# A change to a kernel

A Trainium2 kernel in raw Bass. Each change is traced through the code before it is run; then its result is given, and at the end why.

## The inputs

From the reference program:

~~~python
D_MODEL = 1024
BATCH = 1
SEQ = 512
DEPTH = 2
PLE_DIM = 256
HEAD_DIM = 64
CHUNK = 128
A_HEADS = 4
A_WIDTH = A_HEADS * HEAD_DIM
B_HEADS = 6
B_WIDTH = B_HEADS * HEAD_DIM
RET_THETA = 10000.0
C_HEADS = 6
C_KV_HEADS = 2
C_GROUP = C_HEADS // C_KV_HEADS
C_WIDTH = C_HEADS * HEAD_DIM
C_KV_WIDTH = C_KV_HEADS * HEAD_DIM
WINDOW = 128
ROPE_THETA = 500000.0
ROPE_DIM = HEAD_DIM // 4
MIX_WIDTH = A_WIDTH + B_WIDTH + C_WIDTH
IN_SIZES = (A_WIDTH, A_WIDTH, B_WIDTH, B_WIDTH, B_WIDTH, B_WIDTH, C_WIDTH, C_KV_WIDTH, C_KV_WIDTH)
IN_WIDTH = 2 * A_WIDTH + 4 * B_WIDTH + C_WIDTH + 2 * C_KV_WIDTH
D_FF = ((8 * D_MODEL + 3 * 256 - 1) // (3 * 256)) * 256
EPS = 1e-6
NEG_INF = -1e30
kernel_name = 'hymba_style_gmlp_retention_swa_hybrid'
_drawn_inputs = setup_inputs
def setup_inputs(seed: int = 0) -> dict:
    key = jax.random.key(seed)
    ks = jax.random.split(key, 19)
    f32 = jnp.float32
    def nrm(k, shape, scale):
        return jax.random.normal(k, shape, f32) * scale
    def gain(k, shape):
        return 1.0 + 0.1 * jax.random.normal(k, shape, f32)
    return {
        'x': nrm(ks[0], (BATCH, SEQ, D_MODEL), 1.0),
        'p': nrm(ks[1], (DEPTH, BATCH, SEQ, PLE_DIM), 1.0),
        'norm_mix_pre': gain(ks[2], (DEPTH, D_MODEL)),
        'w_in': nrm(ks[3], (DEPTH, D_MODEL, IN_WIDTH), D_MODEL ** -0.5),
        'gmlp_ln_w': gain(ks[4], (DEPTH, A_WIDTH)),
        'gmlp_ln_b': nrm(ks[5], (DEPTH, A_WIDTH), 0.02),
        'gmlp_ws': nrm(ks[6], (DEPTH, A_HEADS, CHUNK, CHUNK), CHUNK ** -0.5),
        'gmlp_bs': 1.0 + nrm(ks[7], (DEPTH, A_HEADS, CHUNK), 0.1),
        'ret_gn_w': gain(ks[8], (DEPTH, B_WIDTH)),
        'attn_sinks': nrm(ks[9], (DEPTH, C_HEADS), 0.5),
        'w_out': nrm(ks[10], (DEPTH, MIX_WIDTH, D_MODEL), MIX_WIDTH ** -0.5),
        'norm_mix_post': gain(ks[11], (DEPTH, D_MODEL)),
        'norm_ffn_pre': gain(ks[12], (DEPTH, D_MODEL)),
        'w_ffn_in': nrm(ks[13], (DEPTH, D_MODEL, 2 * D_FF), D_MODEL ** -0.5),
        'w_ffn_out': nrm(ks[14], (DEPTH, D_FF, D_MODEL), D_FF ** -0.5),
        'norm_ffn_post': gain(ks[15], (DEPTH, D_MODEL)),
        'w_ple_gate': nrm(ks[16], (DEPTH, D_MODEL, D_MODEL), D_MODEL ** -0.5),
        'w_ple_proj': nrm(ks[17], (DEPTH, PLE_DIM, D_MODEL), PLE_DIM ** -0.5),
        'ple_norm': gain(ks[18], (DEPTH, D_MODEL)),
    }
def setup_inputs(seed=0):
    import zlib
    import numpy as np
    out = dict(_drawn_inputs(seed))
    spreads = {}
    factors = {'gmlp_ln_b': 6.022, 'attn_sinks': 3.251}
    for name, (base, spread) in spreads.items():
        noise = np.random.default_rng([zlib.crc32(name.encode()), seed]).standard_normal(out[name].shape)
        drawn = base * np.exp(spread * noise) if base else spread * noise
        out[name] = jnp.asarray(drawn.astype(out[name].dtype))
    for name, factor in factors.items():
        out[name] = (out[name] * factor).astype(out[name].dtype)
    return out
~~~

## The kernel

This version passes the check below. Parts that the changes do not touch are left out, as marked.

~~~python
import numpy as np
import concourse.bass as bass
from concourse import mybir
F32 = mybir.dt.float32
F32R = mybir.dt.float32r
BF16 = mybir.dt.bfloat16
I32 = mybir.dt.int32
ALU = mybir.AluOpType
ACT = mybir.ActivationFunctionType
AX = mybir.AxisListType
P = 128
D = 1024
S = 512
TILES = S // P
KD = D // P
HD = 64
# ... lines 17 to 52 left out
SIDX = {s: i for i, s in enumerate(STRIPS)}
# ... lines 54 to 59 left out
    layer, s = divmod(g, NS)
# ... lines 61 to 71 left out
LEFT = {1: "A11", 2: "A12", 3: "S4", 4: "A22", 5: "S1", 6: "S2", 7: "S3"}
# ... lines 73 to 75 left out
GRIGHT = {1: "B11", 2: "B21", 3: "B22", 4: "T4", 5: "T1", 6: "T2", 7: "T3"}
# ... lines 77 to 97 left out
def plan_schedule(depth):
# ... lines 99 to 102 left out
    layer = 0
    def add(*e, lay=None):
        ev.append((layer if lay is None else lay, e))
# ... lines 106 to 131 left out
    for layer in range(depth):
# ... lines 133 to 162 left out
        add("hi", SIDX[f[2]])
# ... lines 164 to 167 left out
        add("lo", SIDX[f[2]])
# ... lines 169 to 231 left out
        add("glo", "T2")
        add("prod", 1)
        add("ghi", "B22")
        add("glo", "B22")
        add("keep", 1)
        add("ghi", "S4")
        add("glo", "S4")
        add("prod", 5)
        add("post", "ple", 3)
        add("ghi", "T3")
        add("glo", "T3")
        add("keep", 5)
        add("ghi", "S3")
        add("ghi", "B21")
        add("prod", 6)
        add("keep", 6)
        add("glo", "S3")
        nxt = layer + 1
        add("gsum", "T4")
        add("ghi", "T4")
        add("prod", 3)
        add("glo", "B21")
        add("comb", 3)
        add("sig", 3)
        add("prod", 7)
        add("glo", "T4")
# ... lines 258 to 273 stand in the diff
        add("sig", 4, 0)
        add("gated", 4, 0)
        add("prod", 4, 1)
        if nxt < depth:
            add("T", "mix", 1, lay=nxt)
        add("sig", 4, 1)
        add("gated", 4, 1)
        if nxt < depth:
            add("conv", SIDX[ins[1]], lay=nxt)
            mm(ins[0], 0, nxt)
            add("T", "mix", 2, lay=nxt)
            add("pre", "mix", 2, lay=nxt)
            mm(ins[0], 1, nxt)
            add("T", "mix", 3, lay=nxt)
            add("pre", "mix", 3, lay=nxt)
            add("conv", SIDX[ins[2]], lay=nxt)
            mm(ins[0], 2, nxt)
            mm(ins[1], 0, nxt)
            mm(ins[1], 1, nxt)
            mm(ins[0], 3, nxt)
            add("conv", SIDX[ins[0]] + SLOTS, lay=nxt)
    return ev
ACT_EVAC = ["ckv", "cq", "bv", "a", "bg"]
DVE_EVAC = ["bk", "bq"]
POSTS = ["mix", "ffn", "ple"]
TSTAGES = ["mix", "ffn", "gate"]
def small_tables():
    f = np.float32
    pos = np.arange(S, dtype=f)
# ... lines 303 to 312 left out
    ages = np.arange(S).reshape(TILES, P).T[:, :, None] + 1.0
# ... lines 314 to 324 left out
def build_trunk(nc, depth, x_in, p_t, pre_mix, w_in, ln_w, ln_b, ws_t, bs_t, gn_w, sinks, w_out,
# ... lines 326 to 331 left out
    x = place("x", [P, TILES, D], F32, 0)
    h_hi = place("h_hi", [P, KD, S], F32R, 16)
    h_lo = place("h_lo", [P, KD, S], F32R, 32)
    T_hi = place("T_hi", [P, 4, 4, S // 2], F32R, 48)
    T_lo = place("T_lo", [P, 4, 4, S // 2], F32R, 64)
    mid_T = place("mid_T", [P, FCH - 12, S], F32R, 48)
    mid = place("mid", [P, FCH, S], F32, 80)
    mid_lo = place("mid_lo", [P, FCH, S], F32R, 80)
    T_sum = place("T_sum", [P, 4, 4, S // 2], F32, 64)
    ext_sum = place("ext_sum", [P, 3 * 512], F32, 130)
    h_raw = place("h_raw", [P, 2, 4, S // 2], F32, 116)
# ... lines 343 to 352 left out
    post_w = place("post_w", [P, D], F32, 196)
# ... lines 354 to 361 left out
    silu_g = place("silu_g", [P, S], F32, 205.75)
    y_hi = place("y_hi", [P, KD, S], F32R, 48)
    still = place("still", [P, 512], BF16, 48)
    y_lo = place("y_lo", [P, KD, S], F32R, 64)
# ... lines 366 to 383 left out
    cT = place("cT", [P, 4, S], F32, 123.5)
# ... lines 385 to 391 left out
    upds = {"mix": place("upd", [P, D], F32, 92), "ffn": place("upd_f", [P, D], F32, 128)}
    xn = [place(f"xn{i}", [P, D], F32, 96 + 4 * i) for i in range(2)]
    junk = place("junk", [P, D], BF16, 104)
    junk_f = place("junk_f", [P, D], BF16, 132)
    pre_w = place("pre_w", [P, D], F32, 106)
    ple_n = place("ple_n", [P, TILES, D], F32, 64)
# ... lines 398 to 411 left out
    junk_m = place("junk_m", [P, D], BF16, 56)
    ple_w = place("ple_w", [P, D], F32, 60)
    p_raw = place("p_raw", [P, 2, S], F32, 68)
    p_hi = place("p_hi", [P, 2, S], F32R, 72)
    p_lo = place("p_lo", [P, 2, S], F32R, 76)
# ... lines 417 to 449 left out
    banks = [nc.alloc_psum_tensor(f"bank{i}", [P, 512], F32) for i in range(8)]
    sems = {}
    def sem(name):
        sems[name] = nc.alloc_semaphore(name)
        return sems[name]
# ... lines 455 to 466 left out
    stored = sem("stored")
# ... lines 468 to 481 left out
    ple_ready = sem("ple_ready")
# ... lines 483 to 537 left out
    st_lo = sem("st_lo")
    st_one = sem("st_one")
    st_two = sem("st_two")
    st_five = sem("st_five")
    st_v = sem("st_v")
    st_c12 = sem("st_c12")
    st_c22 = sem("st_c22")
    st_silu1 = sem("st_silu1")
    st_silu2 = sem("st_silu2")
    st_mid1 = sem("st_mid1")
    st_mid2 = sem("st_mid2")
    mid_hi_ready = sem("mid_hi_ready")
    mid_lo_ready = sem("mid_lo_ready")
    p_hi_ready = sem("p_hi_ready")
    p_lo_ready = sem("p_lo_ready")
    last_x = sem("last_x")
    gw_loaded = [sem(f"gw_loaded{i}") for i in range(2)]
    h_copied = sem("h_copied")
    g_sum = sem("g_sum")
    g_hi = sem("g_hi")
    g_lo = sem("g_lo")
    g_mm = sem("g_mm")
    g_kept = [sem(f"g_kept{p}") for p in GATE[:3]]
    g_c12 = sem("g_c12")
    g_c22 = sem("g_c22")
# ... lines 563 to 568 stand in the diff
    schedule = plan_schedule(depth)
    order_mm = {(layer, *e[1:]): i for i, (layer, e) in enumerate(
        [entry for entry in schedule if entry[1][0] == "mm"])}
    last_use = {layer * NS + SIDX[strip]: i for (layer, strip, _), i in order_mm.items()}
    order_yT = []
    for layer, e in schedule:
        if e[0] in ("swa_yT", "ret_yT", "gmlp_yT"):
            order_yT += [(layer, e)] * (2 if e[0] == "gmlp_yT" else 1)
    def y_count(layer, e):
        return len(order_yT) - order_yT[::-1].index((layer, e))
    order_T = [(layer, *e[1:]) for layer, e in schedule if e[0] == "T"]
    def t_count(layer, stage, m, half=1):
        return 2 * order_T.index((layer, stage, m)) + half + 1
    order_h = [(*t, half) for t in order_T for half in range(2) if t[1] != "gate" or t[2] < 2 or half]
    def h_count(layer, stage, m, half=1):
        return order_h.index((layer, stage, m, half)) + 1
    order_sum = [(layer, e[1]) for layer, e in schedule if e[0] == "gsum"]
    order_hi, order_lo = ([(layer, e[1]) for layer, e in schedule if e[0] == kind] for kind in ("ghi", "glo"))
    def sum_count(layer, name):
        return order_sum.index((layer, name)) + 1
    def hi_count(layer, name):
        return order_hi.index((layer, name)) + 1
    def lo_count(layer, name):
        return order_lo.index((layer, name)) + 1
    def g_count(layer, p, t=1):
        return 2 * (layer * len(GATE) + GATE.index(p)) + t + 1
# ... lines 595 to 599 left out
    def right(layer, name):
# ... lines 601 to 603 left out
        if name == "T2":
            hi, lo = four(w_hi[a]), four(w_lo[b])
            return [(hi[:, 2 * i:2 * i + 2, :], t2_sum[i][:], lo[:, 2 * i:2 * i + 2, :]) for i in range(2)]
# ... lines 607 to 612 left out
    def right_at(layer, name, k):
        parts = right(layer, name)
        hi, _, lo = parts[k // 2] if name == "T2" else parts[0]
        k = k % 2 if name == "T2" else k
        return hi[:, k, :], lo[:, k, :]
    def sums(name):
        place_of, half = {"S1": (raw_b, 1), "S2": (raw_a, 0), "S3": (raw_b, 0), "S4": (raw_a, 1)}[name]
        low = low_b if name in ("S1", "S3") else low_a
        cols = slice(S // 2, S) if name in ("S1", "S2") else slice(0, S // 2)
        hi = (h_hi if name in ("S1", "S4") else h_lo)[:, 0:4, cols].rearrange("p k (t c) -> p t k c", t=2)
        return hi, place_of[:, :, half, :, :], low[:, :, half, :, :]
    def left(name, t):
        first, second = slice(t * P, t * P + P), slice(S // 2 + t * P, S // 2 + t * P + P)
        if name[0] == "S":
            return tuple(both[:, t, :, :] for both in sums(name))
        ks = slice(0, 4) if name == "A11" else slice(4, 8)
        cols = second if name == "A22" else first
        return h_hi[:, ks, cols], None, h_lo[:, ks, cols]
    def g_bank(p, t):
        return banks[{5: 0, 3: 0, 1: 2, 6: 2, 7: 2, 4: 2, 2: 4}[p] + t]
# ... lines 633 to 635 left out
    def g_block(p):
        return (2 if p in (7, 4) else 0), slice(512, D) if p in (3, 7) else slice(0, 512)
# ... lines 638 to 640 left out
    def post_used(n):
        layer, stage, m = order_post[n - 1]
        if stage == "ple":
            return ple_ready, layer * TILES + m + 1
# ... lines 645 to 666 left out
    def operand(layer, name, j, n=512):
# ... lines 668 to 679 left out
    def mid_hi(k):
        if k < 4:
            half = (h_hi, h_lo)[k // 2]
            return half[:, k % 2 * 2:k % 2 * 2 + 2, S // 2:S]
# ... lines 684 to 697 left out
    def pieces(g):
        layer, (kind, name, i) = g // NS, STRIPS[g % NS]
# ... lines 700 to 708 left out
        return [view(w, 2 * i + j, 1, 0, D) for j in range(2)]
    def piece_size(g):
        kind, name, _ = STRIPS[g % NS]
        return GROUPS[name][1] * (4 if GROUPS[name][1] == 256 else 2) if kind == "in" else PIECE
    QUARTERS = [slice(q * D // 4, (q + 1) * D // 4) for q in range(4)]
    def ends(layer, m):
        return layer == depth - 1 and m == TILES - 1
    def halves_of(layer, p, t):
        if p == 4 and t and layer == depth - 1:
            return slice(0, 256), slice(256, 512)
        return (slice(0, 512),)
    def in_parts(g, j):
        kind, name, i = STRIPS[g % NS]
# ... lines 722 to 734 left out
    with nc.Block() as block:
        @block.sync
        def _(sp):
# ... lines 738 to 741 left out
            sp.dma_start(x[:, 0, 512:D], x_in[0:P, 512:D]).then_inc(x_loaded[0], 16)
            sp.dma_start(mix_col[:], pre_mix[0]).then_inc(mix_col_loaded, 16)
            for g in range(depth * NS):
                layer, s = divmod(g, NS)
                if s == 0 and layer:
                    sp.wait_ge(g_mm, g_count(layer - 1, 3))
                if s == 3:
                    if layer:
                        sp.wait_ge(g_half, layer)
                        sp.wait_ge(g_late, layer)
# ... lines 752 to 765 left out
                if s == SIDX[("ple", None, 0)]:
                    sp.wait_ge(mm_done, used_count(layer * NS + SIDX[("fo", None, 5)]))
                    if layer + 1 < depth:
                        sp.dma_start(mix_col[:], pre_mix[layer + 1]).then_inc(mix_col_loaded, 16)
                    sp.dma_start(p_raw[:], p_t[layer].rearrange("(k p) t -> p k t", p=P)).then_inc(p_loaded, 16)
                n = piece_size(g)
                for j, view in enumerate(pieces(g)):
                    q = 2 * g + j
                    if q >= RAWS:
                        sp.wait_ge(lo_ready, q - RAWS + 1)
                    dst = raw[q % RAWS][:, 0:n].rearrange("p (k c) -> p k c", k=view.shape[1])
                    if q < 2:
                        sp.dma_start(dst[:, 0:2, :], view[:, 0:2, :]).then_inc(first_raw[q], 16)
                        sp.dma_start(dst[:, 2:4, :], view[:, 2:4, :]).then_inc(raw_loaded[q], 16)
                    else:
                        sp.dma_start(dst, view).then_inc(raw_loaded[q % RAWS], 16)
                    if q == 1:
                        load_x(1)
                        load_x(2)
                        sp.dma_start(tab[:, P:TABLE_W], table[:, P:TABLE_W]).then_inc(table_loaded, 16)
                        load_x(3)
                    if j and s >= FO0 + 4:
                        for k in (s - FO0 - 4,):
                            sp.wait_ge(*fo_used(layer, k))
                            sp.dma_start(gw[:, k, :, :], w_gate[layer, k * P:(k + 1) * P, :].rearrange(
                                "p (h c) -> p h c", h=2)).then_inc(gw_loaded[k // 4], 16)
                    if j and s == SIDX[PLE0]:
                        sp.wait_ge(*fo_used(layer, FCH // 2 - 1))
# ... lines 794 to 808 stand in the diff
                pe.matmul(out_ap, a_hi, b_hi, start=start, stop=False, skip_group_check=True)
                pe.matmul(out_ap, a_hi, b_lo, start=False, stop=False, skip_group_check=True)
                return pe.matmul(out_ap, a_lo, b_hi, start=False, stop=stop, skip_group_check=True)
            def ts(m):
                return slice(m * P, (m + 1) * P)
            def mm_in(layer, g, strip, m):
                _, name, i = strip
                width = GROUPS[name][1]
                n = 1 if width == 256 else 2
                kn = KD // n
                if i == 0:
                    gi = GNAMES.index(name)
                    if gi:
                        pe.wait_ge(*evac(layer, GNAMES[gi - 1], m))
                    else:
                        pe.wait_ge(h_lo_ready, h_count(layer, "mix", m, 0))
                hi = w_hi[slot_of(g)][:, 0:kn * width].rearrange("p (k c) -> p k c", k=kn)
                lo = w_lo[slot_of(g)][:, 0:kn * width].rearrange("p (k c) -> p k c", k=kn)
                for k in range(kn):
                    if g == 0 and m == 0 and k == 6:
                        transposes(0, "mix", 1)
                    if name == "ckv" and k == 4:
                        pe.wait_ge(h_lo_ready, h_count(layer, "mix", m))
                    if g == 0 and k % 4 < 3:
                        pe.wait_ge(first_lo, k - k // 4 + 1)
                    elif g == 0:
# ... lines 835 to 838 left out
                    last = mm3(banks[m][:, 0:width], h_hi[:, kk, ts(m)], h_lo[:, kk, ts(m)],
                               hi[:, k, :], lo[:, k, :], kk == 0, kk == KD - 1)
                return last
            def mm_rows(a_hi, a_lo, k0, g, m, first, final):
                for k in range(2):
                    for half in range(2):
                        c = slice(k * D + half * 512, k * D + half * 512 + 512)
                        last = mm3(banks[2 * m + half][:, :], a_hi[:, k0 + k, ts(m)], a_lo[:, k0 + k, ts(m)],
# ... lines 847 to 849 left out
            def mm_ffn(layer, g, strip, m):
                j = strip[2]
                cols = slice(m * S // 2, (m + 1) * S // 2)
                for part in range(2):
                    pe.wait_ge(lo_ready, 2 * g + part + 1)
                    for k in range(KD):
# ... lines 856 to 858 left out
                        last = mm3(banks[2 * (j % 4) + part][:, cols], w_hi[slot_of(g)][:, c],
                                   w_lo[slot_of(g)][:, c], h_hi[:, k, cols], h_lo[:, k, cols],
                                   k == 0, k == KD - 1)
                return last
            def mm_fo(g, i, m):
                for k in range(2):
                    kk = 2 * i + k
                    t = slice(m % 2 * P, m % 2 * P + P)
                    for half in range(2):
                        c = slice(k * D + half * 512, k * D + half * 512 + 512)
                        last = mm3(banks[2 * m + half][:, :], mid_hi(kk)[:, m // 2, t], mid_lo[:, kk, ts(m)],
                                   w_hi[slot_of(g)][:, c], w_lo[slot_of(g)][:, c], kk == 0, kk == FCH - 1)
                return last
            def product(layer, p, j):
# ... lines 873 to 905 left out
                hi, lo, _ = operand(layer, LEFT[p], j)
                for k in range(4):
                    if p < 4:
                        a, b = RIGHT[p]
                        cols = slice(b * S // 2, (b + 1) * S // 2)
                        r_hi, r_lo = h_hi[:, 4 * a + k, cols], h_lo[:, 4 * a + k, cols]
                    else:
                        i = {5: 0, 6: 1, 7: 2, 4: 3}[p]
                        r_hi, r_lo = T_hi[:, i, k, :], T_lo[:, i, k, :]
                    c = slice(k * P, (k + 1) * P)
                    last = mm3(st_bank(p, j)[:, 0:256], hi[:, c], lo[:, c], r_hi, r_lo,
                               k == 0 and p in (1, 5, 6), k == 3)
                last.then_inc(st_mm, 1)
            def gate_product(layer, p, tiles):
                pe.wait_ge(g_lo, max(lo_count(layer, n) for n in (GLEFT[p], GRIGHT[p]) if n[0] != "A"))
                if p in (1, 5):
                    pe.wait_ge(ple_ready, layer * TILES + {1: 2, 5: 1}[p])
                elif p == 6:
                    pe.wait_ge(g_kept[0], layer + 1)
                elif p == 3:
                    pe.wait_ge(g_kept[1], layer + 1)
                elif p == 7:
                    pe.wait_ge(g_kept[2], layer + 1)
                elif p == 2:
                    pe.wait_ge(g_kept[0], layer + 1)
                else:
# ... lines 932 to 937 stand in the diff
                                   k == 0 and p in (1, 5), k == 3)
                    last.then_inc(g_mm, 1)
            def block_of(layer, strip, m):
                g = layer * NS + SIDX[strip]
                kind, _, i = strip
                if kind not in ("in", "ffn"):
                    pe.wait_ge(lo_ready, 2 * (g + 1))
                if kind == "in":
                    last = mm_in(layer, g, strip, m)
                elif kind == "out":
                    if i == 3:
                        if m < 2:
                            pe.wait_ge(*evac(layer, GNAMES[-1], 2 * m + 1))
                        if m == 2:
                            pe.wait_ge(y_lo_ready, y_count(layer, ("ret_yT", 3)))
                    need = {2: ("ret_yT", m), 3: ("swa_yT", m), 1: ("ret_yT", m), 0: ("gmlp_yT",)}[i]
                    if m == 3:
                        need = ("gmlp_yT",)
                    pe.wait_ge(y_lo_ready, y_count(layer, need))
                    last = mm_rows(y_hi, y_lo, 2 * i, g, m, i == 3, i == 0)
                elif kind == "ffn":
                    if m == 0 and i < 2:
                        pe.wait_ge(h_raw_ready, 4 * layer + 2 * i + 2)
                    elif m == 0:
                        pe.wait_ge(t_raw, 8 * layer + 2)
                    last = mm_ffn(layer, g, strip, m)
# ... lines 964 to 974 left out
            def transposes(layer, stage, m):
                src = x[:, m, :]
# ... lines 977 to 984 left out
                else:
                    n = xn_count(layer, m)
                    src = xn[(n - 1) % 2][:, :]
                for half in range(2):
# ... lines 989 to 992 left out
                    for k in range(4):
                        kk = 4 * half + k
                        last = pe.transpose(t_bank(layer, stage, m, half)[:, k * P:(k + 1) * P],
                                            src[:, kk * P:(kk + 1) * P], T_("ident"))
# ... lines 997 to 1005 left out
            for layer, e in schedule:
# ... lines 1007 to 1034 left out
                elif kind in ("swa_cur", "swa_prev"):
                    c = e[1]
                    k0 = c if kind == "swa_cur" else c - 1
                    if k0 < 0:
                        continue
# ... lines 1040 to 1081 left out
                elif kind == "ret_T":
# ... lines 1083 to 1089 left out
                    for i, src in enumerate((bk, bq)):
                        for j in range(3):
                            last = pe.transpose(banks[4 + i][:, j * P:(j + 1) * P],
                                                src[:, c, j * P:(j + 1) * P], T_("ident"))
# ... lines 1094 to 1103 left out
                elif kind == "ret_o":
# ... lines 1105 to 1109 left out
                    for j in range(3):
# ... lines 1111 to 1113 left out
                        for g in range(2):
                            cols = slice(j * P + g * HD, j * P + (g + 1) * HD)
                            last = pe.matmul(banks[4][:, cols], scm[:, g, j, :], bv[:, c, cols],
# ... lines 1117 to 1153 left out
        def _(act):
            def y_split(layer, e, bank, dst):
                n = y_count(layer, e)
                act.wait_ge(y_T, n)
                act.activation(dst, bank, ACT.Copy).then_inc(y_hi_ready, 1)
            def conv(g, both=(0, 1)):
                if g >= depth * NS:
# ... lines 1161 to 1166 left out
                elif layer and s < SLOTS:
                    act.wait_ge(g_mm, g_count(layer - 1, (3, 2, 4)[s]))
                elif g >= SLOTS:
                    act.wait_ge(mm_done, used_count(g - SLOTS))
                for j in both:
# ... lines 1172 to 1180 left out
                    for i, (cols, col) in enumerate(in_parts(g, j)):
# ... lines 1182 to 1185 left out
                        last = act.activation(w_hi[slot_of(g)][:, j * n + cols.start:j * n + cols.stop],
                                              raw[q % RAWS][:, cols], ACT.Copy,
# ... lines 1188 to 1195 left out
            def pre(layer, stage, m):
# ... lines 1197 to 1207 left out
                act.activation((junk_m if stage == "mix" else junk)[:], x[:, m, :], ACT.Square, scale=D ** -0.5,
                               accum_out=ss_pre[n % 2]).then_inc(pre_sq, 1)
            def split_T(layer, stage, m, halves=(0, 1)):
                for half in halves:
                    dst = h_hi[:, 4 * half:4 * half + 4, m * P:(m + 1) * P]
                    act.wait_ge(x_T, t_count(layer, stage, m, half))
                    src = t_bank(layer, stage, m, half)[:, :].rearrange("p (k t) -> p k t", k=4)
                    act.activation(dst, src, ACT.Copy).then_inc(h_hi_ready, 1)
            def copy_T(layer, m):
# ... lines 1217 to 1219 left out
                for half in range(2):
                    act.wait_ge(x_T, t_count(layer, "gate", m, half))
                    last = act.activation(raw_m[:, half, :, :],
                                          banks[2 * m + half][:, :].rearrange("p (k t) -> p k t", k=4), ACT.Copy)
                last.then_inc(h_copied, 1)
            def hi_op(layer, name):
                if name[0] == "S":
                    act.wait_ge(g_sum, sum_count(layer, name))
                    if name in ("S3", "S4"):
                        act.wait_ge(g_mm, g_count(layer, 1))
                    hi, whole, _ = sums(name)
                    last = act.activation(hi, whole, ACT.Copy)
                else:
# ... lines 1233 to 1240 left out
                    if name == "B21":
                        act.wait_ge(g_mm, g_count(layer, 5))
                    for hi, whole, _ in right(layer, name):
                        last = act.activation(hi, whole, ACT.Copy)
                last.then_inc(g_hi, 1)
            def hi_gate(layer, j):
# ... lines 1247 to 1249 left out
                act.activation(operand(layer, "A11", j, 2 * 512)[0], raw[q % RAWS][:, :],
                               ACT.Copy).then_inc(hi_ready, 1)
            def hi_up(layer, j):
# ... lines 1253 to 1255 left out
                act.activation(operand(layer, "A22", j)[0], raw[q % RAWS][:, 512:1024],
                               ACT.Copy).then_inc(hi_ready, 1)
            def hi_combo(layer, name, j):
                act.wait_ge(st_comb, 4 * (nth(layer, j) - 1) + COMBOS.index(name) + 1)
                hi, _, whole = operand(layer, name, j)
                act.activation(hi, whole, ACT.Copy).then_inc(st_hi, 1)
            for layer, e in schedule:
# ... lines 1263 to 1277 left out
                elif kind == "keep":
                    p = e[1]
                    if p == 6:
                        act.wait_ge(ple_ready, (layer + 1) * TILES)
                    elif p == 1:
                        act.wait_ge(ple_ready, layer * TILES + 3)
                    elif p == 5:
                        act.wait_ge(post_sq, 2 * post_count(layer, "ple", 3))
                    for t in range(2):
                        act.wait_ge(g_mm, g_count(layer, p, t))
                        dst = g_bank(2, t)[:, :] if p == 1 else kept[p][:, t, :]
                        last = act.activation(dst, g_bank(p, t)[:, :], ACT.Copy)
                    last.then_inc(g_kept[GATE.index(p)], 1)
                elif kind == "hi":
                    conv(layer * NS + e[1])
                elif kind == "hraw":
                    m = e[1]
                    for half in range(2):
                        act.wait_ge(h_lo_ready, h_count(layer, "ffn", m, half))
                        act.activation(h_raw[:, half, :, m * P:(m + 1) * P],
                                       banks[2 * m + half][:, :].rearrange("p (k t) -> p k t", k=4),
                                       ACT.Copy).then_inc(h_raw_ready, 1)
                elif kind == "Tc":
                    for i in range(4):
                        act.wait_ge(t_raw, 8 * layer + 5 + i)
                        act.activation(T_hi[:, i, :, :], T_sum[:, i, :, :], ACT.Copy).then_inc(t_hi, 1)
# ... lines 1304 to 1307 left out
                elif kind == "step":
# ... lines 1309 to 1319 left out
                    act.activation(one[:], st_bank(1, j)[:, 0:256], ACT.Copy).then_inc(st_one, 1)
# ... lines 1321 to 1323 left out
                    act.activation(five[j % 2][:], st_bank(5, j)[:, 0:256], ACT.Copy).then_inc(st_five, 1)
# ... lines 1325 to 1329 left out
                    act.activation(two[:], st_bank(6, j)[:, 0:256], ACT.Copy).then_inc(st_two, 1)
# ... lines 1331 to 1347 left out
                elif kind == "split":
                    k = e[1]
                    if k < PLAIN:
                        act.wait_ge(prod_ready, layer * PLAIN + k + 1)
                    else:
                        act.wait_ge(st_mid1, nth(layer, k))
                        act.wait_ge(st_mid2, nth(layer, k))
                    act.wait_ge(*mid_free(layer, k))
                    act.activation(mid_hi(k), mid[:, k, :].rearrange("p (h t) -> p h t", h=2),
                                   ACT.Copy).then_inc(mid_hi_ready, 1)
                elif kind == "post":
                    _, stage, m = e
                    n = post_count(layer, stage, m)
                    spare = junk if stage == "mix" else junk_f
                    strip = {"mix": ("out", None, 0), "ffn": ("fo", None, FCH // 2 - 1),
                             "ple": ("ple", None, 0)}[stage]
                    act.wait_ge(mm_done, mm_count(layer, strip, m))
                    if n > 2:
                        act.wait_ge(post_r, n - 2)
                    after_squares()
                    squares[1] += 2
                    act.activation(spare[:, 0:512], banks[2 * m][:, :], ACT.Square, scale=D ** -0.5,
                                   accum_out=ss_post[n % 2][:, 0:1]).then_inc(post_sq, 1)
                    act.activation(spare[:, 512:D], banks[2 * m + 1][:, :], ACT.Square, scale=D ** -0.5,
                                   accum_out=ss_post[n % 2][:, 1:2]).then_inc(post_sq, 1)
                    if stage == "ffn" and m == 0:
                        act.wait_ge(p_loaded, 16 * (layer + 1))
# ... lines 1375 to 1380 stand in the diff
                    if p == 3:
                        act.wait_ge(g_c12, layer + 1)
                        act.wait_ge(x_new, x_count(layer, "ffn", 3))
                    elif p == 7:
                        act.wait_ge(g_c22, layer + 1)
                    elif p == 2:
                        act.wait_ge(ple_ready, (layer + 1) * TILES)
                    elif e[2] == 0:
# ... lines 1389 to 1397 stand in the diff
                    act.wait_ge(mm_done, mm_count(layer, ("ffn", None, j), 1))
                    if j or layer:
                        act.wait_ge(prod_ready, layer * PLAIN + j)
                    if j == 0:
                        act.wait_ge(gm_vn, (layer + 1) * TILES)
                    act.activation(silu_g[:], banks[2 * (j % 4)][:, :], ACT.Silu).then_inc(silu_ready, 1)
                elif kind == "swa_T":
                    c = e[1]
                    act.wait_ge(swa_T, layer * TILES + c + 1)
                    act.activation(cT[:, :, c * P:(c + 1) * P],
                                   banks[6 + c % 2][:, :].rearrange("p (k t) -> p k t", k=4),
                                   ACT.Copy).then_inc(swa_cT, 1)
                elif kind == "swa_cur":
                    c = e[1]
                    act.wait_ge(swa_cur, layer * TILES + c + 1)
                    if c >= 2:
                        act.wait_ge(y_T, y_count(layer, ("swa_yT", c - 2)))
                    for g in range(2):
                        last = act.activation(prob[c % 2][:, 3 * g:3 * g + 3, :],
                                              swa_bank(c, g)[:, 0:BW].rearrange("p (h t) -> p h t", h=3),
                                              ACT.Copy)
                    last.then_inc(swa_S, 1)
                elif kind == "swa_prev":
                    c = e[1]
                    act.wait_ge(swa_m, layer * TILES + c + 1)
# ... lines 1423 to 1426 left out
                elif kind == "swa_PT" and e[1]:
                    c = e[1]
                    act.wait_ge(swa_PT, layer * TILES + c + 1)
                    act.activation(ptu[c % 2][:, 3:6, :], swa_bank(c, 1)[:, 0:BW].rearrange("p (h t) -> p h t", h=3),
                                   ACT.Copy).then_inc(pt_copied1, 1)
                    act.wait_ge(pt_masked0, layer * TILES + c + 1)
                    act.activation(ptu[c % 2][:, 0:3, :], swa_bank(c, 0)[:, 0:BW].rearrange("p (h t) -> p h t", h=3),
                                   ACT.Copy).then_inc(pt_copied0, 1)
# ... lines 1435 to 1438 left out
                elif kind == "ret_T":
                    c = e[1]
                    act.wait_ge(ret_T, layer * TILES + c + 1)
                    for i in range(2):
                        last = act.activation(kqT[:, i, :, :],
                                              banks[4 + i][:, 0:BW].rearrange("p (k t) -> p k t", k=3),
                                              ACT.Copy)
                    last.then_inc(ret_kqT, 1)
                elif kind == "ret_o":
                    c = e[1]
                    act.wait_ge(ret_o, layer * TILES + c + 1)
                    act.activation(ret_oc[:, c, :], banks[4][:, 0:BW], ACT.Copy)
# ... lines 1451 to 1457 left out
                elif kind == "gmlp_yT":
                    n = y_count(layer, e)
                    for k in range(2):
                        act.wait_ge(y_T, n - 1 + k)
                        act.activation(y_hi[:, k, :], banks[6 + k][:, :], ACT.Copy).then_inc(y_hi_ready, 1)
                elif kind in ("mm", "evac") and e[1][0] == "in":
                    _, strip, m = e
                    name = strip[1]
                    if (kind == "evac") != (layer == 0 and name == "ckv"):
                        continue
                    if strip != group_final(name) or name not in ACT_EVAC:
                        continue
                    act.wait_ge(mm_done, mm_count(layer, strip, m))
                    if name == "ckv":
                        act.wait_ge(pre_r, pre_count(layer, "mix", m))
                        act.activation(ck[:, m, :], banks[m][:, 0:P], ACT.Copy, scale=r_mix[m])
                        act.activation(cv[:, m, :, 0:HD], banks[m][:, P:2 * P].rearrange("p (g d) -> p g d", g=2),
                                       ACT.Copy, scale=r_mix[m]).then_inc(evac_act, 1)
                    elif name == "cq":
                        if m >= 2:
                            act.wait_ge(swa_T, layer * TILES + m - 1)
                        act.activation(cq[m % 2][:].rearrange("p (j g d) -> p g j d", j=3, g=2),
                                       banks[m][:, 0:BW].rearrange("p (g j d) -> p g j d", j=3, g=2),
                                       ACT.Copy, scale=r_mix[m]).then_inc(evac_act, 1)
                    elif name == "bv":
                        act.activation(bv[:, m, :], banks[m][:, 0:BW], ACT.Copy).then_inc(evac_act, 1)
# ... lines 1484 to 1589 left out
        def _(dve):
# ... lines 1591 to 1602 left out
            def conv(g, both=(0, 1)):
                if g >= depth * NS:
                    return
                n = piece_size(g)
                for j in both:
# ... lines 1608 to 1610 left out
                    lo = w_lo[slot_of(g)][:, j * n:(j + 1) * n]
                    hi = w_hi[slot_of(g)][:, j * n:(j + 1) * n].bitcast(F32)
                    for i, (cols, col) in enumerate(in_parts(g, j)):
# ... lines 1614 to 1619 left out
                        if col is None:
                            last = dve.tensor_tensor(lo, raw[q % RAWS][:, cols], hi, ALU.subtract)
                        else:
                            last = dve.scalar_tensor_tensor(out=lo[:, cols], in0=raw[q % RAWS][:, cols],
                                                            scalar=col, in1=hi[:, cols],
                                                            op0=ALU.mult, op1=ALU.subtract)
                    done(last, lo_ready)
            def pre(layer, m):
# ... lines 1628 to 1633 left out
                for c in (slice(0, 512), slice(512, D)):
# ... lines 1635 to 1661 left out
            def y_split(layer, e, bank, hi, lo):
                dve.wait_ge(y_hi_ready, y_count(layer, e))
                done(dve.tensor_tensor(lo, bank, hi.bitcast(F32), ALU.subtract), y_lo_ready)
# ... lines 1665 to 1669 left out
            def split_T(layer, stage, m, halves=(0, 1)):
                for half in halves:
                    src = t_bank(layer, stage, m, half)[:, :].rearrange("p (k t) -> p k t", k=4)
                    hi = h_hi[:, 4 * half:4 * half + 4, m * P:(m + 1) * P]
                    lo = h_lo[:, 4 * half:4 * half + 4, m * P:(m + 1) * P]
                    dve.wait_ge(h_hi_ready, h_count(layer, stage, m, half))
                    done(dve.tensor_tensor(lo, src, hi.bitcast(F32), ALU.subtract), h_lo_ready)
            def gate_sum(layer, name):
                if name[0] == "S":
# ... lines 1679 to 1710 left out
            def lo_op(layer, name):
                dve.wait_ge(g_hi, hi_count(layer, name))
                for hi, whole, low in ([sums(name)] if name[0] == "S" else right(layer, name)):
                    last = dve.tensor_tensor(low, whole, hi.bitcast(F32), ALU.subtract)
                done(last, g_lo)
            combos = {}
            def differences(layer, p, part):
                cols = slice(p * P, (p + 1) * P)
                top, low = (banks[4 + 2 * p + i][:, :].rearrange("p (k t) -> p k t", k=4) for i in range(2))
                t1, t2, t3, t4 = (T_sum[:, i, :, cols] for i in range(4))
                if part:
                    landed(combos["T2"])
                    done(dve.tensor_tensor(t3, t2, h_raw[:, 0, :, cols], ALU.subtract), t_raw)
                    done(dve.tensor_tensor(t4, h_raw[:, 1, :, cols], t2, ALU.subtract), t_raw)
                    return
                dve.wait_ge(h_raw_ready, 4 * layer + 2 * p + 2)
                landed(done(dve.tensor_tensor(t1, top, h_raw[:, 0, :, cols], ALU.subtract), t_raw))
# ... lines 1728 to 1744 left out
            def lo_combo(layer, name, j):
# ... lines 1746 to 1748 left out
                hi, lo, whole = operand(layer, name, j)
                done(dve.tensor_tensor(lo, whole, hi.bitcast(F32), ALU.subtract),
                     lo_ready if name == "S3" else st_lo)
            def lo_gate(layer, j):
                q = 2 * (layer * NS + F0 + j)
                dve.wait_ge(hi_ready, q + (1 if j == PLAIN else 0))
                hi, lo, _ = operand(layer, "A11", j, 2 * 512)
                done(dve.tensor_tensor(lo, raw[q % RAWS][:, :], hi.bitcast(F32), ALU.subtract), st_lo)
            def lo_up(layer, j):
                q = 2 * (layer * NS + F0 + j) + 1
                dve.wait_ge(hi_ready, q + (2 if j < LAST else 1))
                hi, lo, _ = operand(layer, "A22", j)
                done(dve.tensor_tensor(lo, raw[q % RAWS][:, 512:1024], hi.bitcast(F32), ALU.subtract), lo_ready)
# ... lines 1762 to 1769 left out
                combos["C22"] = done(dve.tensor_tensor(five[j % 2][:], st_bank(7, j)[:, 0:256], five[j % 2][:],
                                                       ALU.add), st_c22)
            def mid2(layer, j):
                dve.wait_ge(st_silu2, nth(layer, j))
                landed(combos["C22"])
                done(dve.tensor_tensor(mid[:, j, 256:512], silu_u[:], five[j % 2][:], ALU.mult), st_mid2)
            for layer, e in schedule:
                kind = e[0]
                if kind == "conv" and layer * NS + e[1] == 0:
                    split_T(0, "mix", 0, (0,))
                    conv(0, (0,))
                    split_T(0, "mix", 0, (1,))
                    conv(0, (1,))
                elif kind == "conv":
                    conv(layer * NS + e[1], e[2:] or (0, 1))
                elif kind == "T" and e[1] == "gate":
                    split_T(layer, "gate", e[2], (0, 1) if e[2] < 2 else (1,))
                elif kind == "T" and (layer, *e) != (0, "T", "mix", 0) and e[1:] != ("ffn", 1):
                    split_T(layer, e[1], e[2])
                elif kind == "gsum":
                    gate_sum(layer, e[1])
                elif kind == "glo":
                    lo_op(layer, e[1])
                elif kind == "comb":
                    p = e[1]
                    dve.wait_ge(g_kept[2 if p == 3 else 1], layer + 1)
                    for t in range(2):
                        dve.wait_ge(g_mm, g_count(layer, p, t))
                        b = g_bank(p, t)[:, :]
                        if p == 3:
                            last = dve.tensor_tensor(b, b, kept[6][:, t, :], ALU.add)
                        else:
                            last = dve.tensor_tensor(kept[5][:, t, :], b, kept[5][:, t, :], ALU.add)
                    done(last, g_c12 if p == 3 else g_c22)
                elif kind == "lo":
                    conv(layer * NS + e[1])
                elif kind == "diff":
                    differences(layer, e[1], e[2])
                elif kind == "Tc":
                    dve.wait_ge(t_raw, 8 * layer + 8)
                    for i in range(4):
                        dve.wait_ge(t_hi, 4 * layer + i + 1)
                        done(dve.tensor_tensor(T_lo[:, i, :, :], T_sum[:, i, :, :],
                                               T_hi[:, i, :, :].bitcast(F32), ALU.subtract), t_lo)
                elif kind == "first":
                    c = PLAIN
                    combo(layer, "S1", c)
                    lo_gate(layer, c)
                    combo(layer, "S2", c)
                    lo_combo(layer, "S1", c)
                    combo(layer, "S4", c)
                    lo_combo(layer, "S2", c)
                    combo(layer, "S3", c)
                    lo_combo(layer, "S4", c)
                    lo_combo(layer, "S3", c)
                elif kind == "step":
# ... lines 1826 to 1873 left out
                elif kind == "post":
# ... lines 1875 to 1893 left out
                    if stage == "ple":
                        done(last, ple_ready)
# ... lines 1896 to 1910 left out
                elif kind == "gated" and e[1] in (3, 7):
# ... lines 1912 to 1917 left out
                    done(dve.tensor_tensor(both, both, sig[p][:], ALU.add), g_half if p == 3 else g_late)
                elif kind == "gated":
# ... lines 1920 to 1922 left out
                    for t in e[2:] or (0, 1):
                        m = m0 + t
                        for i, cols in enumerate(halves_of(layer, p, t)):
                            dve.wait_ge(g_sig, n + t + i + 1)
                            s = sig[p][:, t, cols]
                            part = slice(block.start + cols.start, block.start + cols.stop)
                            step(dve.tensor_tensor(s, s, ple_n[:, m, part], ALU.mult))
                            done(dve.tensor_tensor(x[:, m, part], x[:, m, part], s, ALU.add),
                                 last_x if ends(layer, m) else x_new)
# ... lines 1932 to 2038 left out
                elif kind in ("mm", "evac") and e[1][0] == "in":
                    _, strip, m = e
                    name = strip[1]
                    if (kind == "evac") != (layer == 0 and name == "ckv"):
                        continue
                    if strip != group_final(name):
                        continue
# ... lines 2046 to 2061 left out
def kernel(x, p, norm_mix_pre, w_in, gmlp_ln_w, gmlp_ln_b, gmlp_ws, gmlp_bs, ret_gn_w, attn_sinks,
# ... lines 2063 to 2066 left out
    depth = w_in.shape[0]
    table, later = small_tables()
    values = {
        "x_in": np.asarray(x)[0],
        "p_t": np.asarray(p)[:, 0].transpose(0, 2, 1),
        "pre_mix": np.asarray(norm_mix_pre).reshape(depth, KD, P).transpose(0, 2, 1), "pre_ffn": norm_ffn_pre,
# ... lines 2073 to 2075 left out
        "gn_w": np.asarray(ret_gn_w).reshape(depth, 3, P).transpose(0, 2, 1), "sinks": attn_sinks, "w_out": w_out, "post_mix": norm_mix_post,
# ... lines 2077 to 2086 left out
    out = nc.dram_tensor("out", [S, D], F32, kind="ExternalOutput").ap()
    build_trunk(nc, depth, *args, out)
    r = run_bass_kernel_spmd(nc, [arrays], core_ids=[0])
    return r.results[0]["out"].reshape(1, S, D)
~~~

## The check

Each version is built for the chip and then run in the instruction-level simulator with its race detector on. The run must end, and the outputs must be finite and agree with the reference within bounds. A version can fail by a data race, a semaphore race, a deadlock, NaN or inf, wrong values, a read of memory that it has not written, or a refusal by the build. The simulator fills memory that was never written with NaN and refuses most reads of bytes that still belong to an earlier tile.

## Change 1, to the kernel above

~~~diff
--- before.py
+++ after.py
@@ -258,16 +258,20 @@
         add("gated", 3)
         if nxt < depth:
             add("conv", SIDX[ins[0]], lay=nxt)
+        if layer == depth - 1:
+            add("aside")
         add("comb", 7)
         add("sig", 7)
         add("prod", 2)
         add("sig", 2)
+        if nxt == depth:
+            add("gated", 7)
         add("gated", 2)
         if nxt < depth:
             add("pre", "mix", 0, lay=nxt)
         if nxt < depth:
             add("pre", "mix", 1, lay=nxt)
-        add("gated", 7)
+            add("gated", 7)
         add("prod", 4, 0)
         if nxt < depth:
             add("T", "mix", 0, lay=nxt)
@@ -563,6 +567,8 @@
     g_sig = sem("g_sig")
     g_half = sem("g_half")
     g_late = sem("g_late")
+    g_aside = sem("g_aside")
+    g_first = sem("g_first")
     pool_step = sem("pool_step")
     pool_init = sem("pool_init")
     dve_step = sem("dve_step")
@@ -794,15 +800,18 @@
                         sp.dma_start(ple_w[:], ple_norm[layer:layer + 1, :].partition_broadcast(P)).then_inc(ple_w_loaded, 16)
                     if q == 4:
                         sp.dma_start(later_m[:], later).then_inc(consts_loaded, 16)
+            halves = out.rearrange("(m p) d -> p m d", p=P)[:, :, 512:D]
+            sp.wait_ge(g_half, depth)
+            sp.dma_start(halves[:, 0:2, :], x[:, 0:2, 512:D]).then_inc(stored, 16)
+            sp.wait_ge(g_late, depth)
+            sp.dma_start(halves[:, 2:TILES, :], x[:, 2:TILES, 512:D]).then_inc(stored, 16)
             for m in range(TILES - 1):
                 sp.wait_ge(x_new, x_count(depth - 1, "gate", m))
-                sp.dma_start(out[m * P:(m + 1) * P, :], x[:, m, :]).then_inc(stored, 16)
-            sp.wait_ge(g_late, depth)
-            sp.dma_start(out[S - P:S, 512:D], x[:, TILES - 1, 512:D]).then_inc(stored, 16)
+                sp.dma_start(out[m * P:(m + 1) * P, 0:512], x[:, m, 0:512]).then_inc(stored, 16)
             for q, cols in enumerate(QUARTERS[0:2]):
                 sp.wait_ge(last_x, q + 1)
                 sp.dma_start(out[S - P:S, cols], x[:, TILES - 1, cols]).then_inc(stored, 16)
-            sp.wait_ge(stored, 16 * (TILES + 2))
+            sp.wait_ge(stored, 16 * (TILES + 3))
         @block.tensor
         def _(pe):
             def mm3(out_ap, a_hi, a_lo, b_hi, b_lo, start, stop):
@@ -932,6 +941,16 @@
                     pe.wait_ge(g_c22, layer + 1)
                 for t in tiles:
                     hi, _, lo = left(GLEFT[p], t)
+                    parts = halves_of(layer, p, t)
+                    if len(parts) == 2:
+                        pe.wait_ge(g_aside, 1)
+                        for i, cols in enumerate(parts):
+                            for k in range(4):
+                                r_hi, r_lo = right_at(layer, GRIGHT[p], k)
+                                last = mm3((g_bank(p, t), banks[7])[i][:, cols], hi[:, k, :], lo[:, k, :],
+                                           r_hi[:, cols], r_lo[:, cols], False, k == 3)
+                            last.then_inc((g_first, g_mm)[i], 1)
+                        continue
                     for k in range(4):
                         r_hi, r_lo = right_at(layer, GRIGHT[p], k)
                         last = mm3(g_bank(p, t)[:, :], hi[:, k, :], lo[:, k, :], r_hi, r_lo,
@@ -1375,6 +1394,10 @@
                         act.activation(p_hi[:], p_raw[:], ACT.Copy).then_inc(p_hi_ready, 1)
                 elif kind == "pre":
                     pre(layer, e[1], e[2])
+                elif kind == "aside":
+                    act.wait_ge(ple_ready, (layer + 1) * TILES)
+                    act.wait_ge(g_mm, g_count(layer, 7))
+                    act.activation(banks[7][:, 256:512], g_bank(4, 1)[:, 256:512], ACT.Copy).then_inc(g_aside, 1)
                 elif kind == "sig":
                     p = e[1]
                     m, _ = g_block(p)
@@ -1389,9 +1412,14 @@
                         act.wait_ge(g_half, layer + 1)
                     for t in e[2:] or (0, 1):
                         src = kept[5][:, t, :] if p == 7 else g_bank(p, t)[:, :]
-                        if p in (2, 4):
-                            act.wait_ge(g_mm, g_count(layer, p, t))
-                        for cols in halves_of(layer, p, t):
+                        parts = halves_of(layer, p, t)
+                        for i, cols in enumerate(parts):
+                            if len(parts) == 2 and i == 0:
+                                act.wait_ge(g_first, 1)
+                            elif p in (2, 4):
+                                act.wait_ge(g_mm, g_count(layer, p, t))
+                            if i:
+                                src = banks[7][:, :]
                             act.activation(sig[p][:, t, cols], src[:, cols], ACT.Sigmoid).then_inc(g_sig, 1)
                 elif kind == "mid":
                     j = e[1]
~~~

### Trace

1. Hunks in order.
 - Schedule: in the last layer `aside` goes before `comb 7`, and `gated 7` goes before `gated 2`; other layers keep `gated 7` after `pre`.
 - Semaphores: `g_aside` and `g_first` are new.
 - SP: two stores of columns 512:1024 on `g_half` and `g_late`, three of columns 0:512, two quarters, and a final count of `TILES + 3`.
 - PE: product 4, t=1, last layer, is split between bank 3 columns 0:256 and bank 7 columns 256:512.
 - ACT `aside`: copies bank 3 columns 256:512 to bank 7.
 - ACT `sig`: split waits, and a source in bank 7.

2. Store count. The increments are 2 + 3 + 2 = 7 DMAs, 7·16 = 112, and the wait is `16 * (TILES + 3)` = 112. It agrees.

3. Does each store follow its writer? `g_block(3)` is (0, 512:D) and `g_block(7)` is (2, 512:D), so `g_half` covers x tiles 0–1 and `g_late` tiles 2–3 of the right half. Products 2 and 4 cover columns 0:512 of tiles 0–1 and 2–3. Their `gated` branch adds into `x[:, m, part]` and increments `x_new`, or `last_x` for tile 3. SP waits `x_count(depth - 1, "gate", m)` for m = 0, 1, 2 and `last_x` 1, 2 for the quarters. Every column is stored once, after its add.

4. Does moving `gated 7` break a count? Its done goes to `g_late`, not `x_new`, so the `x_new` order of products 2 and 4 is unchanged. ACT emits `sig 7` and `sig 2` before it in both orders, so no new wait cycle appears. Lines 1912 to 1917, which hold its exact `g_sig` wait, are left out. The order of `sig` is not changed.

5. Deadlock over `aside`? ACT waits for `ple_ready` = (layer+1)·4 and `g_mm` of product 7. Product 7 on PE needs `g_lo` for T4, with `ghi T4` earlier on ACT and `glo T4` earlier on DVE, plus `g_kept[2]`, which ACT signals at `keep 6`, also earlier. Nothing product 7 needs comes after `aside`. PE waits `g_aside` only at product 4. No cycle.

6. Product 4, t=1, by hand. `halves_of` gives (0:256, 256:512) only for p=4, t=1, last layer. Part 0: k = 0..3, three matmuls each, `start=False`, into bank 3 columns 0:256, then `g_first` +1. Part 1: the same into bank 7 columns 256:512, then `g_mm` +1. `g_mm` still rises once per tile, so later counts hold. t=0 keeps the whole-bank path on bank 2. The right operands are sliced on their last axis, 256 wide; the left tile stays 128.

7. Does bank 7 accumulate or overwrite? ACT's write leaves the written-bits alone, so they must already be set. The PLE product for tile 3 goes to `banks[2 * m + half]`, banks 6 and 7, and `post ple 3` reads them. No printed event of the last layer between these and `aside` writes bank 7: `g_bank` gives the gate products banks 0 to 5, and the next layer's transposes are under `nxt < depth`. The PLE matmuls cover all 512 columns of bank 7, so the bits are set, and by the Trainium skill's PSUM page a matmul without the first flag adds to the engine-written data. `keep 1` seeds banks 4 and 5 for product 2 the same way. The sum is right.

8. Is bank 7 free when `aside` writes? ACT waits for all four `ple_ready` of the layer, signalled by DVE at the end of each PLE post. PE follows by `g_aside`. The copy is fp32 in PSUM, legal for ACT.

9. The `sig` halves. i=0 waits `g_first` 1 and reads bank 3 columns 0:256 while PE writes bank 7; the banks differ. i=1 waits `g_mm` for t=1 and reads `banks[7][:, 256:512]`. `g_sig` still gets two increments, matching `n + t + i + 1`. This closes.

10. Who else uses bank 3 during `aside`? ACT reads `g_bank(4, 1)` = `banks[2 + 1]`, after `g_mm` reaches `g_count(layer, 7)`, which is t=1. DVE's `comb 7`, next in the schedule, does for t=1 `dve.wait_ge(g_mm, g_count(layer, 7, 1))` and then reads `b = g_bank(7, 1)` = bank 3, in `tensor_tensor(kept[5][:, t, :], b, kept[5][:, t, :], ALU.add)`. Both engines are released by the same increment. Does another wait order them? `comb 7` also waits `g_kept[1]`, set at `keep 5`, long before; it does not wait for `g_aside`. `aside` waits `ple_ready` and `g_mm`, not `g_c22`. On DVE, `gated 3` before it needs `sig 3`, which precedes `aside` on ACT, so that gives no order either. `g_c22` and `g_aside` reach PE and `sig`, both later. The two reads are unordered.

11. Does a read against a read count? The bytes do not conflict: both only read. But the Trainium skill's PSUM page states that ScalarE and VectorE on one bank and quadrant at once collide, reads against reads included, with wrong data for the readers; access must be guarded by bank. Both accesses span all 128 partitions, so all four quadrants meet. The printed code avoids this elsewhere: `hraw` on ACT waits `h_lo_ready`, DVE's finished read of the same bank, before its own read. If product 7's t=1 finishes after DVE has done t=0, the two start together.

12. Weighing. Stores, counts, seed bits and operands close. The unordered ACT and DVE reads of bank 3 after `g_mm` of product 7 remain, a bank conflict. No printed line orders them. The doubt is whether the detector reports two reads. The forecast is a data race on PSUM bank 3 between `aside` and `comb 7`.

Verdict before the run: it fails with a data race (chance of passing: 34 in 100).

### Result

The version failed with a data race.

~~~text
PsumBankConflict: PSUM bank conflict (core 0): DVE READ(bank3) and the earlier Activation READ(bank3) both use PSUM bank 3, partitions 0-31, and nothing orders them: the earlier instruction is Activation instruction #1037 and engine DVE is only synchronized with Activation instructions through #1036.
Prior Instruction I-12199 : ACT Activation wait:S[g_mm]>=24 out=[dt.float32@bank7_set+256:[[512, 128], [1, 256]]] in=[dt.float32@bank3_set+256:[[512, 128], [1, 256]], 0, 1, 0] func=ActivationFunctionType.Copy  update:S[g_aside]++1
Current Instruction I-15847 : DVE TensorTensor wait:S[g_mm]>=24 out=[dt.float32@kept5_143_set+512:[[1024, 128], [1, 512]]] in=[dt.float32@bank3_set:[[512, 128], [1, 512]], dt.float32@kept5_143_set+512:[[1024, 128], [1, 512]]] op=AluOpType.add  update:S[g_c22]++1
~~~

## Trying a fix

Step 10 found this: #1037 is the `aside` copy from bank 3, I-15847 is `comb 7` at t=1 (`kept5` +512), and both wait `g_mm` >= 24. DVE's read needs an edge from ACT's; `g_aside`, already raised by that copy, supplies it.

~~~diff
--- before.py
+++ after.py
@@ -1823,4 +1823,6 @@
                     dve.wait_ge(g_kept[2 if p == 3 else 1], layer + 1)
                     for t in range(2):
+                        if p == 7 and t and layer == depth - 1:
+                            dve.wait_ge(g_aside, 1)
                         dve.wait_ge(g_mm, g_count(layer, p, t))
                         b = g_bank(p, t)[:, :]
~~~

DVE now reads bank 3 only after ACT's copy has completed. No cycle arises: `aside` needs `ple_ready` and product 7, and both precede `comb 7`; ACT waits for `g_c22` only afterwards, at `sig 7`. No count changes, and t=0 stays free on bank 2. The remaining risk is a hidden fault in the left-out waits of the moved `gated 7`, or in the seed of bank 7, whose written-bits the PLE matmuls should have left set. Chance of passing: 86 in 100.

The patched version passed the check.

The pass confirms the missing edge in the simulator; the patched version was not run on a chip. The wait cures the fault. It orders only t=1 in the last layer, where `comb 7` and `aside` share bank 3, and leaves t=0 on bank 2 free. It gives up the overlap of the two reads, which the rule forbids anyway. The forecast's doubt about `gated 7` rested on left-out lines, and this run did not report a fault there.

## Why change 1 failed

By the Trainium skill's PSUM page, two engines may not use one bank and quadrant at once, two reads included. Before the change, ACT next read bank 3 after product 7 at `sig 4`, behind product 4, and PE issued product 4 only after `pe.wait_ge(g_c22, layer + 1)`. On a chip, overlapping reads would raise `PSUM_COLLISION` and mostly return wrong data. This kernel on a chip is not run.

The trace in hindsight. The forecast before the run was right. Step 10 decided it and step 11 supplied the rule. Step 5 is false in one detail: `GRIGHT[7]` is `"T3"`, so T4 is not an operand that product 7 has to wait for. T4 is the right operand of product 4, and `glo T4` even stands after `prod 7` in the schedule. The conclusion of step 5 holds: the printed `ghi` and `glo` entries of T3 and S3 stand before `prod 7`, and neither run deadlocked.

The open doubt in step 12, whether the detector reports two reads, is settled: it does. Step 4 left the exact `g_sig` wait of `gated 7` to left-out lines, and step 7 rested the set bits of bank 7 on printed events only. The patched version changes neither and passes, so in the simulator the moved `gated 7` and the seeded sum in bank 7 hold.

To carry over. When a change adds a PSUM access on one engine, check that something orders it against each access of another engine to the same bank and quadrant, even if both only read or their bytes are disjoint. A semaphore increment that both wait for does not order the two.
